# A change to a kernel

A Trainium2 kernel in raw Bass. Each change is traced through the code before it is run; then its result is given, and at the end why.

## The inputs

From the reference program:

~~~python
D_MODEL = 1024
BATCH = 1
SEQ = 256
DEPTH = 2
DEC_BATCH = 8
DEC_SEQ = 1
PAST_LEN = 2048
PAGE_SIZE = 128
D_A = D_MODEL // 2
D_B = D_MODEL // 2
CONV_A = 3
CONV_B = 31
D_IN = 3 * D_A + 2 * D_B
POOL_WINDOWS = (2, 4, 8, 16)
N_POOL = len(POOL_WINDOWS)
POOL_GROUP = D_MODEL // N_POOL
POOL_CTX = max(POOL_WINDOWS) - 1
D_FF = 2816
N_EXPERTS = 8
TOP_K = 2
D_FF_EXPERT = 3584
MOE_BLOCK = 128
N_EVEN = (DEPTH + 1) // 2
N_ODD = DEPTH // 2
EPS = 1e-6
kernel_name = "hybrid_conv_pool_moe_adaln_step"
_drawn_inputs = setup_inputs
def setup_inputs(seed: int = 0) -> dict:
    key = jax.random.key(seed)
    ks = jax.random.split(key, 32)
    f32 = jnp.float32
    nrm = lambda k, s, sc: jax.random.normal(k, s, f32) * sc
    D = D_MODEL
    return {
        "x_prompt": nrm(ks[0], (BATCH, SEQ, D), 1.0),
        "x_sample": nrm(ks[1], (DEC_BATCH, DEC_SEQ, D), 1.0),
        "state_a": nrm(ks[2], (N_EVEN, DEC_BATCH, CONV_A - 1, D_A), 1.0),
        "state_b": nrm(ks[3], (N_EVEN, DEC_BATCH, CONV_B - 1, D_B), 0.5),
        "state_c": nrm(ks[4], (N_ODD, DEC_BATCH, POOL_CTX, D), 1.0),
        "c_prompt": nrm(ks[5], (BATCH, D), 1.0),
        "c_sample": nrm(ks[6], (DEC_BATCH, D), 1.0),
        "w_ada": nrm(ks[7], (DEPTH, D, 6 * D), 0.5 * D ** -0.5),
        "b_ada": nrm(ks[8], (DEPTH, 6 * D), 0.02),
        "norm_mix": 1.0 + nrm(ks[9], (DEPTH, D), 0.02),
        "norm_ffn": 1.0 + nrm(ks[10], (DEPTH, D), 0.02),
        "norm_out": 1.0 + nrm(ks[11], (D,), 0.02),
        "w_in": nrm(ks[12], (N_EVEN, D, D_IN), D ** -0.5),
        "w_conv_a": nrm(ks[13], (N_EVEN, CONV_A, D_A), CONV_A ** -0.5),
        "w_conv_b": nrm(ks[14], (N_EVEN, CONV_B, D_B), CONV_B ** -0.5),
        "b_conv_b": nrm(ks[15], (N_EVEN, D_B), 0.02),
        "ln_b_g": 1.0 + nrm(ks[16], (N_EVEN, D_B), 0.02),
        "ln_b_b": nrm(ks[17], (N_EVEN, D_B), 0.02),
        "w_out": nrm(ks[18], (N_EVEN, D_A + D_B, D), (D_A + D_B) ** -0.5),
        "w_ffn_gate": nrm(ks[19], (N_EVEN, D, D_FF), D ** -0.5),
        "w_ffn_up": nrm(ks[20], (N_EVEN, D, D_FF), D ** -0.5),
        "w_ffn_down": nrm(ks[21], (N_EVEN, D_FF, D), D_FF ** -0.5),
        "w_pool": nrm(ks[22], (N_ODD, N_POOL, POOL_GROUP, POOL_GROUP), POOL_GROUP ** -0.5),
        "pool_scale": 1.0 + nrm(ks[23], (N_ODD, D), 0.1),
        "w_router": nrm(ks[24], (N_ODD, D, N_EXPERTS), D ** -0.5),
        "b_router": nrm(ks[25], (N_ODD, N_EXPERTS), 0.01),
        "w_exp_gate": nrm(ks[26], (N_ODD, N_EXPERTS, D, D_FF_EXPERT), D ** -0.5),
        "w_exp_up": nrm(ks[27], (N_ODD, N_EXPERTS, D, D_FF_EXPERT), D ** -0.5),
        "w_exp_down": nrm(ks[28], (N_ODD, N_EXPERTS, D_FF_EXPERT, D), D_FF_EXPERT ** -0.5),
    }
def setup_inputs(seed=0):
    import zlib
    import numpy as np
    out = dict(_drawn_inputs(seed))
    spreads = {}
    factors = {'norm_out': 22.027,
     'b_conv_b': 8.0,
     'ln_b_g': 24.739,
     'ln_b_b': 27.187,
     'norm_ffn': 5.357,
     'pool_scale': 9.843,
     'b_router': 8.0}
    for name, (base, spread) in spreads.items():
        noise = np.random.default_rng([zlib.crc32(name.encode()), seed]).standard_normal(out[name].shape)
        drawn = base * np.exp(spread * noise) if base else spread * noise
        out[name] = __import__('jax').numpy.asarray(drawn.astype(out[name].dtype))
    for name, factor in factors.items():
        out[name] = (out[name] * factor).astype(out[name].dtype)
    return out
~~~

## The kernel

This version passes the check below. Parts that the changes do not touch are left out, as marked.

~~~python
from contextlib import ExitStack
import concourse.bass as bass
from concourse import mybir
F32 = mybir.dt.float32
I32 = mybir.dt.int32
ALU = mybir.AluOpType
ACT = mybir.ActivationFunctionType
ENG = mybir.EngineType
AX_X = mybir.AxisListType.X
P = 128
D = 1024
DT = D // P
NP = 256
NS = 8
NT = NP + NS
# ... lines 16 to 19 left out
WINDOWS = (2, 4, 8, 16)
# ... lines 21 to 23 left out
NE = 8
# ... lines 25 to 27 left out
UNIT = 2048
RING = 14
BLK = 512
KH = 2
GRP = 32
WIDE = 160
SMALL = 64
BOTH = WIDE + SMALL
# ... lines 36 to 38 left out
MOST = {"large": WIDE // GRP, "small": SMALL // GRP}
# ... lines 40 to 43 left out
QUAD = 4
SPAN = DFE // QUAD
SPLIT = ((0, 512), (QUAD * 512, 384))
GMAX = BOTH // GRP
DQ = D // QUAD
DOWN_PARTS = (2, 2, 2, 2, 2, 2, 2, 2, 3, 3, 3, 3)
DOWN_UNITS = len(DOWN_PARTS)
HALVES = {"large": (0, 1), "small": (1, 0)}
PHASES = tuple((role, kind, HALVES[role][f])
               for kind, f in (("gate", 0), ("up", 0), ("gate", 1), ("up", 1), ("down", 0), ("down", 1)) for role in ROLES)
# ... lines 54 to 63 left out
def schedule():
# ... lines 65 to 67 left out
    for i, blk in enumerate(IN_ORDER):
# ... lines 69 to 76 left out
    steps += late[:2] + [("ssq", 1)] + late[2:6] + [("gate", 0), ("up", 0), ("new_ab",), ("gate", 1), ("up", 1)] + late[6:8]
    late = late[8:] + ada_steps(1, 1)
    for i in range(2, FFN_STEPS):
        steps += [("gate", i)] + late[:1] + [("up", i)] + late[1:3]
# ... lines 81 to 85 left out
def pair_loads():
    starts, at = [], 0
    for role, kind, half in PHASES:
        for i in DOWN_LOADS[half] if kind == "down" else range(DT):
            size = DOWN_PARTS[i] * D if kind == "down" else QUAD * SPLIT[half][1]
# ... lines 91 to 102 left out
def weight_stream(w_ada, w_in, w_out, w_gate, w_up, w_down, w_pool):
# ... lines 104 to 109 left out
    for step in schedule():
# ... lines 111 to 116 left out
        elif step[0] == "out":
            block(w_out[0][step[2] * DA:(step[2] + 1) * DA, :], step[1] * BLK)
        elif step[0] in ("gate", "up"):
            c0 = step[1] * BLK
            block((w_gate if step[0] == "gate" else w_up)[0], c0, min(BLK, DFF - c0))
    units.append((w_pool[0].rearrange("g (k p) n -> p (g k) n", p=P), 8, 256))
    return units
# ... lines 124 to 129 stand in the diff
def step_of(g, groups, most):
    return 1 + most - groups if g == groups - 1 else 1
def columns_of(role, g):
    return WIDE - (g + 1) * GRP if role == "large" else WIDE + g * GRP
def bank_uses():
    u = []
    turn = [0]
# ... lines 137 to 140 left out
    for step in schedule():
# ... lines 142 to 167 left out
        elif step[0] in ("gate", "up"):
# ... lines 169 to 184 left out
def build(nc, x_prompt, x_sample, state_a, state_b, state_c, c_prompt, c_sample, w_ada, b_ada, norm_mix,
# ... lines 186 to 192 left out
    plan, bank_total = bank_uses()
    with ExitStack() as ctx:
        def sb(name, shape, dt=F32):
            return ctx.enter_context(nc.sbuf_tensor(name, shape, dt))
        def sem(name):
            return ctx.enter_context(nc.semaphore(name))
        bank = [ctx.enter_context(nc.psum_tensor(f"bank{b}", [P, 512], F32)) for b in range(8)]
        filled = [sem(f"bank{b}_filled") for b in range(8)]
        emptied = [sem(f"bank{b}_emptied") for b in range(8)]
        ring = sb("ring", [P, RING, UNIT])
        ring_loaded = [sem(f"ring{s}_loaded") for s in range(RING)]
        expert_loaded = [sem(f"expert{s}_loaded") for s in range(LOAD_SEMS)]
        ring_used = sem("ring_used")
        ROWS = sb("ROWS", [P, 3072])
        HT = sb("HT", [P, DT * NT])
        BIG = sb("BIG", [P, FT * NT])
        MIX = sb("MIX", [P, 4224])
# ... lines 210 to 247 left out
        h_rows = cut(ROWS, 0, 3, D)
        xg = cut(HT, 0, DT, BOTH)
        sil = cut(MIX, 0, MOST["large"], 512)
        out_rows = cut(MIX, 0, GMAX, DQ)
        slot_row = cut(MIX, 2560, BOTH)
        hid_t = sb("hid_t", [P, 3328])
        new_c_rows = cut(hid_t, 0, 2, D)
        COND = sb("COND", [P, 2444])
# ... lines 256 to 260 left out
        before = cut(COND, 1220, P)
# ... lines 262 to 270 left out
        pick = [cut(MIX, 3936, BOTH), cut(HT, DT * BOTH, BOTH), cut(COND, 1792, BOTH)]
        out_gain = cut(hid_t, 0, D)
        posb = cut(BIG, 0, NE, NT)
        wgtb = cut(BIG, NE * NT, NE, NT)
        place = [cut(BIG, (2 * NE + g) * NT, NT) for g in range(GMAX - 1)] + [cut(COND, 1792 + BOTH, NT)]
# ... lines 276 to 289 left out
        slot_col = sb("slot_col", [P, 2, 2, MOST["large"]])
# ... lines 291 to 318 left out
        mask = sb("mask", [P, 3, NE])
        pm = sb("pm", [P, 3, 2 * NE])
        pmT = sb("pmT", [2 * NE, NT])
        pos_tab = sb("pos_tab", [P, 3, 2 * NE + 2])
        flag_f = sb("flag_f", [P, 2 * NE + 1])
        flag = sb("flag", [P, 2 * NE + 1], I32)
        pm_rows = nc.dram_tensor("pm_rows", [2 * NE, NT], F32).ap()
        s = {}
        def on(name):
            if name not in s:
                s[name] = sem(name)
            return s[name]
# ... lines 331 to 340 left out
        def window(eng, i, d0, d1):
            w, dst, src = WINDOWS[i], bufs[i % 2], bufs[(i + 1) % 2]
# ... lines 343 to 347 left out
        def head(i):
            w, here = WINDOWS[i], slice(2 * i, 2 * i + 2)
# ... lines 350 to 352 left out
        def difference(i):
            w, here = WINDOWS[i], slice(2 * i, 2 * i + 2)
# ... lines 355 to 387 left out
        def _(sp):
            sp.dma_start(c_rows[0:1, :], c_prompt).then_inc(on("c_loaded"), 16)
            sp.dma_start(c_rows[1:NC, :], c_sample).then_inc(on("c_loaded"), 16)
            def weights(n):
# ... lines 392 to 394 left out
                dst = ring[:, (n + SLOT0) % RING, 0:kn * cols].rearrange("p (k n) -> p k n", k=kn)
                sp.dma_start(dst, src).then_inc(ring_loaded[n % RING], 16)
# ... lines 397 to 423 left out
            ring_flat = ring[:].rearrange("p s n -> p (s n)")
            def pair_units(experts, base, first=False):
                for n, (role, kind, i, start, size) in enumerate(LOADS):
                    at = start % (RING * UNIT)
                    if first and n == DT:
                        sp.wait_ge(on("flags_ready"), 1)
# ... lines 430 to 441 left out
                    sp.dma_start(ring_flat[:, at:at + size], src).then_inc(expert_loaded[n % LOAD_SEMS], 16)
# ... lines 443 to 447 left out
            passes = sp.value_load(flag[0:1, 2 * NE:2 * NE + 1], min_val=1, max_val=2)
# ... lines 449 to 453 left out
            sp.dma_start(out_gain, norm_out.unsqueeze(0).to_broadcast([P, D])).then_inc(on("out_gain_loaded"), 16)
            for t in range(3):
                n = TILES[t][1]
                sp.wait_ge(on("y_made"), 2 * t + 2)
                dst = y_sample[:, 0, :] if t == 2 else y_prompt[0, t * P:(t + 1) * P, :]
                sp.dma_start(dst, y_rows[0:n, t, :]).then_inc(on("y_stored"), 16)
            sp.wait_ge(on("y_stored"), 3 * 16)
        @block.gpsimd
        def _(pool):
            g = nc.gpsimd
            chain = [0]
            def link(ins):
                chain[0] += 1
                ins.then_inc(on("pool_chain"), 1)
                pool.wait_ge(on("pool_chain"), chain[0])
# ... lines 469 to 473 left out
            g.memset(pos_tab[:], -1.0)
# ... lines 475 to 483 left out
            for i, w in enumerate(WINDOWS):
# ... lines 485 to 497 left out
            for j in range(QUAD):
                here, half = slot_i[j * GRP:(j + 1) * GRP, :], 2 * MOST["large"]
                link(g.iota(here[:, 0:half], [[CAPS[0], 2], [GRP, MOST["large"]]], base=GRP, channel_multiplier=-1))
                link(g.iota(here[:, half:2 * half], [[CAPS[1], 2], [GRP, MOST["large"]]], base=1, channel_multiplier=1))
            link(g.iota(count_i[:], [[1, 16]], base=1, channel_multiplier=0))
            g.tensor_copy(slot_col[:].rearrange("p r a b -> p (r a b)"), slot_i[:])
# ... lines 504 to 507 left out
            def sample_mod(n):
# ... lines 509 to 518 left out
                link(g.tensor_tensor(hs, xT[:, :, NP:NT], gain[:, n, :, 1:NC], ALU.mult))
                pool.wait_ge(on("rstd_ready"), n + 1)
                link(g.tensor_tensor(hs, hs, rstd[:, NP:NT].unsqueeze(1).to_broadcast([P, DT, NS]), ALU.mult))
                g.tensor_tensor(hs, hs, shift_of(n)[:, :, 1:NC], ALU.add).then_inc(on("hs_ready"), 1)
            def add_squares(n):
                for d in range(1, DT):
                    pool.wait_ge(on("sq_ready"), n * DT + d + 1)
                    ins = g.tensor_tensor(sq[:, 0, :], sq[:, 0, :], sq[:, d, :], ALU.add)
# ... lines 527 to 529 left out
            def pool_samples():
                pool.wait_ge(on("hs_ready"), 3)
                ends = diff[:, :, NP:NT]
                link(g.tensor_tensor(ends, hT[:, :, NP:NT], own_share[:].unsqueeze(2).to_broadcast([P, DT, NS]), ALU.mult))
                g.tensor_tensor(ends, ends, st_sum[:], ALU.add).then_inc(on("ends_ready"), 1)
            for n in range(4):
                if n in (1, 2):
                    add_squares(n)
                sample_mod(n)
                if n == 2:
                    pool_samples()
            pool.wait_ge(filled[plan["ssq3"][0]], plan["ssq3"][1])
            g.memset(h_rows[:, 2, :], 0.0).then_inc(on("rows_cleared"), 1)
            pool.wait_ge(filled[plan["pool7"][0]], plan["pool7"][1])
            g.iota(slot_row[:, 0:WIDE].bitcast(I32), [[-1, WIDE]], base=WIDE, channel_multiplier=0).then_inc(on("slots_i"), 1)
# ... lines 545 to 550 stand in the diff
            chain = [0]
            def link(ins):
                chain[0] += 1
                ins.then_inc(on("act_chain"), 1)
                act.wait_ge(on("act_chain"), chain[0])
            def wait_bank(label):
                b, n = plan[label]
                act.wait_ge(filled[b], n)
                return bank[b]
            def empty(label, ins):
                ins.then_inc(emptied[plan[label][0]], 1)
            def landed(label):
                act.wait_ge(emptied[plan[label][0]], plan[label][1])
# ... lines 564 to 567 left out
            act.dma_start(b_rt[:], b_router.to_broadcast([P, NE])).then_inc(on("router_loaded"), 16)
            for d in range(1, DT, 2):
                empty(f"x{d}", a.activation(xT[:, d, :], wait_bank(f"x{d}")[:, 0:NT], ACT.Copy))
# ... lines 571 to 594 left out
            for j in range(2):
                src = wait_bank(f"state_b{j}")[:, 0:480].rearrange("p (t b k) -> p t b k", t=2, b=NS)
                for t in range(2):
                    ins = a.activation(st_b[:, 2 * j + t, :, 0:KB - 1], src[:, t], ACT.Copy)
# ... lines 599 to 602 left out
            for t in range(CT):
                src = wait_bank("state_a")[:, 0:64].rearrange("p (t b k) -> p t b k", t=CT, b=NS)
                ins = a.activation(st_a[:, t, :, 0:KA - 1], src[:, t], ACT.Copy)
# ... lines 606 to 608 left out
            def ada_copy(layer, sb):
# ... lines 610 to 613 left out
                empty(label, a.activation(ada_part, wait_bank(label)[:], ACT.Copy))
# ... lines 615 to 620 left out
            for step in steps[steps.index(("in", IN_ORDER[0])):]:
# ... lines 622 to 633 left out
                elif step[1] == 1:
                    for t in range(CT):
                        label = f"in1_{t}"
                        empty(label, a.activation(a_c[:, t, :], wait_bank(label)[:, 0:NT], ACT.Copy))
# ... lines 638 to 654 left out
            def store_new_ab():
                for i, (label, rows, dst) in enumerate((
# ... lines 657 to 659 left out
                    empty(label, a.activation(new_rows[0:rows, i, :], wait_bank(label)[0:rows, :], ACT.Copy))
                    act.wait_ge(emptied[b], n)
                    act.dma_start(dst, new_rows[0:rows, i, :]).then_inc(on("new_stored"), 16)
                act.dma_start(state_c_rows[0:NS * CTX, :], state_c[0].rearrange("b k d -> (b k) d")).then_inc(on("state_c_loaded"), 16)
            for i in range(FFN_STEPS):
                for t in ffn_tiles(i):
                    empty(f"gate{t}", a.activation(hid0[:, t, :], wait_bank(f"gate{t}")[:, 0:NT], ACT.Silu))
# ... lines 667 to 672 left out
            for j in range(2):
                src = wait_bank(f"state_c{j}")[:, 0:480].rearrange("p (t b k) -> p (t b) k", t=4, b=NS)
                dst = st_c[:, 4 * j:4 * j + 4].rearrange("p t b k -> p (t b) k")
                empty(f"state_c{j}", a.activation(dst, src, ACT.Copy))
# ... lines 677 to 684 left out
            for j in range(2):
                label = f"new_c_prompt{j}"
                empty(label, a.activation(new_c_rows[0:CTX, 0, j * 512:(j + 1) * 512], wait_bank(label)[0:CTX, :], ACT.Copy))
            def rows(t):
                n = TILES[t][1]
                for h in range(2):
                    label = f"rows{t}{h}"
                    empty(label, a.activation(h_rows[0:n, t, h * 512:(h + 1) * 512], wait_bank(label)[0:n, :], ACT.Copy))
            rows(0)
            rows(1)
            act.wait_ge(on("centred_logits"), 1)
            a.activation(pr[:], lg[:], ACT.Exp).then_inc(on("exp_ready"), 1)
            act.wait_ge(on("rows_cleared"), 1)
            rows(2)
# ... lines 699 to 707 stand in the diff
                        cols = SPLIT[half][1]
                        for g in range(n):
                            act.wait_ge(on(f"{role}_gate_done"), p * 2 * most + (s * most + g + 1))
                            a.activation(hidT[role, half][g], bank[GATE_BANKS[role][g]][:, 0:cols],
                                         ACT.Silu).then_inc(on(f"{role}_silu"), step_of(g, n, most))
                take_batch(p + 1)
                act.wait_ge(on("large_out_done"), p + 1)
                for i in range(0, groups[0], 4):
                    n = min(2, groups[0] - i)
                    ins = a.activation(out_rows[:, i:i + n, :], bank[OUT_BANKS["large"][i // 2]][:, 0:n * DQ]
                                       .rearrange("p (t n) -> p t n", t=n), ACT.Copy)
                ins.then_inc(on("large_rows_ready"), 1)
                act.wait_ge(on("small_out_done"), p + 1)
                n, at = groups[1], MOST["large"]
                a.activation(out_rows[:, at:at + n, :], bank[OUT_BANKS["small"][0]][:, 0:n * DQ]
                             .rearrange("p (t n) -> p t n", t=n), ACT.Copy).then_inc(on("small_rows_ready"), 1)
            for j in range(2):
                landed(f"new_c_prompt{j}")
# ... lines 726 to 739 stand in the diff
                each_pair(act, ENG.Activation, "act", ps, pair_scalar)
            a.preload_act_table_set("natural_log_exp_and_others")
            for t in range(3):
                n = TILES[t][1]
                for h in range(2):
                    act.wait_ge(on("y_turned"), 2 * t + h + 1)
                    ins = a.activation(sil[0:n, 2 * t + h - (t == 2), :], bank[TAIL_BANKS[2 * t + h]][0:n, :], ACT.Square,
# ... lines 747 to 755 left out
        def _(dve):
            v = nc.vector
            chain = [0]
            def link(ins):
                chain[0] += 1
                ins.then_inc(on("dve_chain"), 1)
                dve.wait_ge(on("dve_chain"), chain[0])
            def wait_bank(label):
                b, n = plan[label]
                dve.wait_ge(filled[b], n)
                return bank[b]
            def empty(label, ins):
                ins.then_inc(emptied[plan[label][0]], 1)
            def landed(label):
                dve.wait_ge(emptied[plan[label][0]], plan[label][1])
            dve.sem_inc(on("x_updated"), DT)
# ... lines 772 to 778 left out
            def make_gain(n, norm):
                v.scalar_tensor_tensor(gain[:, n], scale_of(n), 1.0, norm.unsqueeze(2).to_broadcast([P, DT, NC]),
                                       ALU.add, ALU.mult).then_inc(on("gain_ready"), 1)
                dve.wait_ge(on("gain_ready"), n + 1)
            def add_ada(layer, sb):
                n = SUPERS * layer + sb + 1
                label = f"turn{layer}_{sb}"
                here = slice(16 * sb, 16 * sb + 16)
                src = wait_bank(label)[:].rearrange("p (f j c) -> p j f c", f=4, j=4)[:, :, :, 0:NC]
                empty(label, v.tensor_tensor(mod[:, layer, here, :].rearrange("p (j f) c -> p j f c", j=4), src,
                                             bada[:, layer, here].rearrange("p (j f) -> p j f", j=4).unsqueeze(3)
                                             .to_broadcast([P, 4, 4, NC]), ALU.add))
# ... lines 791 to 793 left out
            def scaled(n):
                for d in range(DT):
                    v.scalar_tensor_tensor(hT[:, d, 0:NP], xT[:, d, 0:NP], gain[:, n, d, 0:1], rstd[:, 0:NP],
                                           ALU.mult, ALU.mult).then_inc(on("scaled"), 1)
            def residual(d, src, g):
                v.scalar_tensor_tensor(xT[:, d, 0:NP], src[:, 0:NP], g[:, d, 0:1], xT[:, d, 0:NP], ALU.mult, ALU.add)
                return v.tensor_tensor(tmp8[:, d, :], src[:, NP:NT], g[:, d, 1:NC], ALU.mult)
            def add_samples():
                return v.tensor_tensor(xT[:, :, NP:NT], xT[:, :, NP:NT], tmp8[:], ALU.add)
            def block_residual(name, n, g):
                for d in range(DT):
                    label = f"{name}{d}"
                    src = wait_bank(label)
                    v.tensor_tensor(tmp8[:, d, :], src[:, NP:NT], g[:, d, 1:NC], ALU.mult).then_inc(on("samples_scaled"), 1)
                    empty(label, v.scalar_tensor_tensor(xT[:, d, 0:NP], src[:, 0:NP], g[:, d, 0:1], xT[:, d, 0:NP],
                                                        ALU.mult, ALU.add))
                    dve.wait_ge(on("samples_scaled"), (n - 1) * DT + d + 1)
                    v.tensor_tensor(xT[:, d, NP:NT], xT[:, d, NP:NT], tmp8[:, d, :], ALU.add).then_inc(on("x_ready"), 1)
# ... lines 812 to 819 left out
            link(v.tensor_tensor(prod_b[:, :, :, 0:last], st_b[:, :, :, 0:last],
                                 v_conv_b[:, :, 0:last].unsqueeze(2).to_broadcast([P, CT, NS, last]), ALU.mult))
# ... lines 822 to 836 left out
            v.tensor_tensor(yb[:, :, NP:NT], yb[:, :, NP:NT], prod_b[:, :, :, last], ALU.add).then_inc(on("conv_b_samples"), 1)
            def mixer_a():
# ... lines 839 to 846 left out
                for k in range(KA):
                    for t in range(CT):
                        src, tap, dst = up_a[:, t, k:k + NP], v_conv_a[:, t, k:k + 1], a_c[:, t, 0:NP]
# ... lines 850 to 857 left out
                v.tensor_reduce(a_c[:, :, NP:NT], tmp_a, AX_X, ALU.add).then_inc(on("mixer_a_done"), 1)
# ... lines 859 to 880 left out
            for t in range(CT):
                label = f"in0_{t}"
                empty(label, v.tensor_tensor(mixed[t], wait_bank(label)[:, 0:NT], a_c[:, t, :], ALU.mult))
# ... lines 884 to 894 left out
            for t in range(CT):
                v.tensor_tensor(yb[:, t, :], yb[:, t, :], rstd[:], ALU.mult).then_inc(on("ln_scaled"), 1)
# ... lines 897 to 899 left out
            for i in range(FFN_STEPS):
                for t in ffn_tiles(i):
                    label = f"up{t}"
                    src = wait_bank(label)
                    gb, gn = plan[f"gate{t}"]
                    dve.wait_ge(emptied[gb], gn)
                    empty(label, v.tensor_tensor(hid0[:, t, :], src[:, 0:NT], hid0[:, t, :], ALU.mult))
# ... lines 907 to 910 left out
            link(v.tensor_tensor(gate_s[:], gate_of(2), v_scale.unsqueeze(2).to_broadcast([P, DT, NC]), ALU.mult))
            for j in range(2):
                b, n = plan[f"state_c{j}"]
                dve.wait_ge(emptied[b], n)
            for i, w in enumerate(WINDOWS):
                st = st_c[:, 2 * i:2 * i + 2, :, CTX - (w - 1):].rearrange("p t b k -> p (t b) k")
                ins = v.tensor_reduce(st_sum[:, 2 * i:2 * i + 2, :].rearrange("p t b -> p (t b)"), st, AX_X, ALU.add)
            link(ins)
            v.tensor_tensor(st_sum[:], st_sum[:], st_share[:].unsqueeze(2).to_broadcast([P, DT, NS]), ALU.mult)
# ... lines 920 to 951 left out
            brt = b_rt[:].unsqueeze(1).to_broadcast([P, 2, NE])
            dve.wait_ge(on("router_loaded"), 2 * 16)
            v.tensor_tensor(lg[:, 0:2, :], src[:, 0:2 * NE].rearrange("p (t e) -> p t e", e=NE), brt, ALU.add)
            empty("logits", v.tensor_tensor(lg[0:NS, 2, :], src[0:NS, 2 * NE:3 * NE], b_rt[0:NS, :], ALU.add))
            landed("logits")
            wide3 = stat[:].unsqueeze(2).to_broadcast([P, 3, NE])
# ... lines 958 to 960 left out
            for t in range(3):
                mine = lg[:, t, :].unsqueeze(2).to_broadcast([P, NE, NE])
                other = lg[:, t, :].unsqueeze(1).to_broadcast([P, NE, NE])
                ins = v.tensor_tensor(beats[:, t, :, 1, :], other, mine, ALU.is_equal)
                v.tensor_tensor(beats[:, t, :, 0, :], other, mine, ALU.is_gt)
            link(ins)
            link(v.tensor_tensor(beats[:, :, :, 1, :], beats[:, :, :, 1, :],
                                 tri[:].unsqueeze(1).to_broadcast([P, 3, NE, NE]), ALU.mult))
            link(v.tensor_reduce(mask[:].rearrange("p t e -> p (t e)"),
                                 beats.rearrange("p t e a f -> p (t e) (a f)"), AX_X, ALU.add))
            v.scalar_tensor_tensor(mask[:], mask[:], 2.0, valid[:], ALU.is_lt, ALU.mult).then_inc(on("mask_ready"), 1)
            dve.wait_ge(on("mask_ready"), 1)
            dve.wait_ge(on("exp_ready"), 1)
            link(v.tensor_tensor(pr[:], pr[:], mask[:], ALU.mult))
            link(v.tensor_reduce(stat[:], pr[:], AX_X, ALU.add))
# ... lines 976 to 983 stand in the diff
            link(v.tensor_tensor(rank[:], keys[:, 1, :], lead[:], ALU.add))
            mine = rank[:].unsqueeze(2).to_broadcast([P, NE, NE])
            other = rank[:].unsqueeze(1).to_broadcast([P, NE, NE])
            v.tensor_tensor(beats[:, 0, :, 0, :], other, mine, ALU.is_gt)
            link(v.tensor_tensor(beats[:, 0, :, 1, :], other, mine, ALU.is_equal))
            link(v.tensor_tensor(beats[:, 0, :, 1, :], beats[:, 0, :, 1, :], tri[:], ALU.mult))
            link(v.tensor_reduce(rank[:], beats[:, 0].rearrange("p e a f -> p e (a f)"), AX_X, ALU.add))
            link(v.tensor_tensor(order, rank[:].unsqueeze(1).to_broadcast([P, NE, NE]),
                                 rank_at[:].unsqueeze(2).to_broadcast([P, NE, NE]), ALU.is_equal))
            link(v.tensor_tensor(moved[:, 0:2], keys[:].unsqueeze(2).to_broadcast([P, 2, NE, NE]),
                                 order.unsqueeze(1).to_broadcast([P, 2, NE, NE]), ALU.mult))
            link(v.tensor_reduce(sorted_keys[:], moved[:, 0:2], AX_X, ALU.add))
# ... lines 996 to 998 left out
            link(v.tensor_tensor(excess[:], excess[:], fits[:].unsqueeze(1).to_broadcast([P, 2, NE]), ALU.is_gt))
            link(v.tensor_tensor(excess[:], excess[:], forms[:].unsqueeze(1).to_broadcast([P, 2, NE]), ALU.mult))
            v.tensor_reduce(flag_f[:, 0:NE].rearrange("p (a j) -> p a j", a=2),
                            excess[:].rearrange("p a (j r) -> p a j r", r=2), AX_X, ALU.add)
            v.tensor_copy(flag_f[:, NE:2 * NE], sorted_keys[:, 0, :])
            link(v.tensor_scalar(flag_f[:, 2 * NE:2 * NE + 1], stat[:, 0:1], 0.0, 1.0, ALU.is_gt, ALU.add))
            v.tensor_copy(flag[:], flag_f[:]).then_inc(on("flags_ready"), 1)
            link(v.tensor_tensor(moved, pm[:].rearrange("p t (a e) -> p (t a) e", a=2).unsqueeze(2)
                                 .to_broadcast([P, 6, NE, NE]), order.unsqueeze(1).to_broadcast([P, 6, NE, NE]), ALU.mult))
            v.tensor_reduce(pm_sorted.rearrange("p t (a e) -> p (t a) e", a=2), moved, AX_X,
                            ALU.add).then_inc(on("pm_ready"), 1)
            dve.wait_ge(on("pm_ready"), 1)
# ... lines 1011 to 1024 stand in the diff
            dve.wait_ge(on("flags_ready"), 1)
            passes = dve.value_load(flag[0:1, 2 * NE:2 * NE + 1], min_val=1, max_val=2)
            def blocks_of(prod, cols):
                return prod.rearrange("p (j b i) -> p j i b", j=QUAD, b=GRP)
            def pair_vector(p, j, groups):
# ... lines 1030 to 1041 stand in the diff
                        cols = SPLIT[half][1]
                        for g in range(n):
                            dve.wait_ge(on(f"{role}_silu"), p * 2 * most + (s * most + g + 1))
                            dve.wait_ge(on(f"{role}_up_done"), p * 2 * most + (s * most + g + 1))
                            here, prod = hidT[role, half][g], bank[GATE_BANKS[role][g]][:, 0:cols]
                            v.tensor_tensor(prod, prod, here, ALU.mult).then_inc(on(f"{role}_hid"), step_of(g, n, most))
                            dve.wait_ge(on(f"{role}_hid"), p * 2 * most + (s * most + g + 1))
                            v.transpose(here, blocks_of(prod, cols)).then_inc(on(f"{role}_hidT"), step_of(g, n, most))
                dve.wait_ge(on("large_out_done"), p + 1)
                n = min(2, groups[0] - 2)
                v.tensor_copy(out_rows[:, 2:2 + n, :], bank[OUT_BANKS["large"][1]][:, 0:n * DQ]
                              .rearrange("p (t n) -> p t n", t=n)).then_inc(on("large_rows_ready"), 1)
                for h in range(2):
                    for i in range(QUAD):
                        dve.wait_ge(on("scattered"), p * DT + (h * QUAD + i + 1))
                        residual(2 * i + h, bank[PLACE_BANKS[h][i]], gate_of(3)).then_inc(on("x_updated"), 1)
                dve.wait_ge(on("x_updated"), p * DT + 2 * DT)
                add_samples().then_inc(on("samples_added"), 1)
                dve.wait_ge(on("samples_added"), p + 1)
            pass_now = [None]
            dve.wait_ge(on("tables_spread"), 2 * 16)
            dve.wait_ge(on("new_stored"), 6 * 16)
            with dve.Fori(0, passes) as ps:
                pass_now[0] = ps
                each_pair(dve, ENG.DVE, "dve", ps, pair_vector)
            dve.wait_ge(on("out_gain_loaded"), 16)
            for t in range(3):
                n = TILES[t][1]
                dve.wait_ge(on("y_root"), t + 1)
                for h in range(2):
                    here = slice(h * 512, (h + 1) * 512)
                    v.scalar_tensor_tensor(y_rows[0:n, t, here], bank[TAIL_BANKS[2 * t + h]][0:n, :], out_root[0:n, t, 1:2],
                                           out_gain[0:n, here], ALU.mult, ALU.mult).then_inc(on("y_made"), 1)
        @block.tensor
        def _(pe):
            t_ = nc.tensor
            next_unit = [0]
            def claim(label):
                b, n = plan[label]
                if n > 1:
                    pe.wait_ge(emptied[b], n - 1)
                return bank[b]
            def fill(label, ins):
                ins.then_inc(filled[plan[label][0]], 1)
            def unit():
# ... lines 1087 to 1090 left out
                return ring[:, (n + SLOT0) % RING, 0:kn * cols].rearrange("p (k n) -> p k n", k=kn)
# ... lines 1092 to 1094 left out
            def turn(out, in_, rows):
                return t_.transpose(out, in_, ident[0:rows, 0:rows])
            def cond():
# ... lines 1098 to 1103 left out
                pe.wait_ge(emptied[plan["cond"][0]], plan["cond"][1])
# ... lines 1105 to 1111 left out
            def x_tile(d):
# ... lines 1113 to 1115 left out
                for t, (c0, n) in enumerate(TILES):
# ... lines 1117 to 1163 left out
            def ada_turn(layer, sb):
                acc, label = f"acc{layer}_{sb}", f"turn{layer}_{sb}"
                pe.wait_ge(emptied[plan[acc][0]], plan[acc][1])
# ... lines 1167 to 1202 left out
            def hid0_ready(k):
                bk, n = plan[f"up{k}"]
                pe.wait_ge(emptied[bk], n)
            def ya_ready(k):
                for t in range(k + 1):
                    bk, n = plan[f"in0_{t}"]
                    pe.wait_ge(emptied[bk], n)
# ... lines 1210 to 1221 left out
            for step in schedule():
# ... lines 1223 to 1252 left out
                elif kind in ("gate", "up"):
                    gemm([f"{kind}{t}" for t in ffn_tiles(step[1])], h_tile, DT,
                         h_ready(1) if (kind, step[1]) == ("gate", 0) else None)
# ... lines 1256 to 1265 left out
            def new_c(what, c0, n):
                for j in range(2):
                    label = f"new_c_{what}{j}"
                    b = claim(label)
                    for t in range(4):
                        ins = t_.transpose(b[0:n, t * P:(t + 1) * P], hT[:, 4 * j + t, c0:c0 + n], ident[:])
# ... lines 1272 to 1278 left out
            for d in range(DT):
# ... lines 1280 to 1283 left out
                for k in range(2):
                    ins = t_.matmul(b[:, 0:NT], w[:, 2 * g + k, (d % 2) * P:(d % 2 + 1) * P], diff[:, 2 * g + k, :],
# ... lines 1286 to 1292 left out
            def keep_on(times):
                for _ in range(times):
                    t_.matmul(bank[0][:, 0:P], ident[:], ones[:], start=True, stop=True, skip_group_check=True)
            b0, n0 = plan["rows00"]
            pe.wait_ge(emptied[b0], n0 - 1)
            keep_on(10)
# ... lines 1299 to 1301 left out
            for k in range(DT):
                pe.wait_ge(on("h_ready"), 3 * DT + k + 1)
                ins = t_.matmul(b[0:NE, 0:NT], router[:, k, :], hT[:, k, :], start=(k == 0), stop=(k == DT - 1))
            fill("logits_t", ins)
            def rows(t):
                c0, n = TILES[t]
                for h in range(2):
                    label = f"rows{t}{h}"
                    b = claim(label)
                    for k in range(4):
                        ins = t_.transpose(b[0:n, k * P:(k + 1) * P], hT[:, 4 * h + k, c0:c0 + n], ident[:])
# ... lines 1313 to 1315 left out
            pe.wait_ge(emptied[bt], nt)
            b = claim("logits")
            for t, (c0, n) in enumerate(TILES):
# ... lines 1319 to 1324 left out
            t_.matmul(b[:, 0:3 * NE], before[:], mask[:].rearrange("p t e -> p (t e)"), start=True, stop=False,
                      skip_group_check=True)
            for r in range(3):
                n = 3 - r
                ins = t_.matmul(b[:, (r + 1) * NE:4 * NE].rearrange("p (a e) -> p a e", a=n), ones[:],
                                mask[:, r, :].unsqueeze(1).to_broadcast([P, n, NE]), start=False, stop=(r == 2),
                                skip_group_check=True)
# ... lines 1332 to 1359 stand in the diff
                def load(parts):
                    n = next_load[0]
                    next_load[0] += 1
                    _, _, _, start, size = LOADS[n]
                    at = start % (RING * UNIT)
                    pe.wait_ge(expert_loaded[n % LOAD_SEMS], p * 64 + 16 * (n // LOAD_SEMS + 1))
                    return n, ring_flat[:, at:at + size].rearrange("p (k n) -> p k n", k=parts)
                def bank_free(role, kind, s, g):
                    most = MOST[role]
                    if kind == "up":
                        pe.wait_ge(on(f"{role}_silu"), p * 2 * most + (s * most + g + 1))
                    elif s:
                        pe.wait_ge(on(f"{role}_hidT"), p * 2 * most + (g + 1))
                    else:
                        pe.wait_ge(on("x_updated"), p * DT + (GATE_BANKS[role][g] + 1))
                        if GATE_BANKS[role][g] in GATHER_BANKS:
                            pe.wait_ge(on("xg_ready"), p * 4 + (GATE_BANKS[role][g] + 1))
# ... lines 1377 to 1383 stand in the diff
                            if k == 0:
                                bank_free(role, kind, s, g)
                            c0 = columns_of(role, g)
                            for i in range(QUAD):
                                ins = t_.matmul(bank[GATE_BANKS[role][g]][i * GRP:(i + 1) * GRP, 0:cols],
                                                xg[:, k, c0:c0 + GRP], w[:, :, i * cols // QUAD:(i + 1) * cols // QUAD],
                                                start=(k == 0), stop=(k == DT - 1))
                                if n and g == 0 and i == 0:
                                    ins.then_inc(ring_used, 1)
                            if k == DT - 1:
                                ins.then_inc(on(f"{role}_{kind}_done"), step_of(g, groups, MOST[role]))
# ... lines 1395 to 1403 stand in the diff
                        parts = DOWN_PARTS[u]
                        n, w = load(parts)
                        first, last = u == DOWN_LOADS[half][0] and not s, u == DOWN_LOADS[half][-1] and s
                        for jj in range(parts):
                            c0 = (2 * u + jj if half == 0 else 3 * (u - 8) + jj) * GRP
                            for g in range(groups):
                                b = bank[OUT_BANKS[role][g // 2]]
                                for i in range(QUAD):
                                    ins = t_.matmul(b[i * GRP:(i + 1) * GRP, (g % 2) * DQ:(g % 2 + 1) * DQ],
                                                    hidT[role, half][g][:, c0:c0 + GRP], w[:, jj, i * DQ:(i + 1) * DQ],
                                                    start=bool(first and jj == 0 and g % 2 == 0),
                                                    stop=bool(last and jj == parts - 1), skip_group_check=True)
# ... lines 1416 to 1419 left out
                def place_part(role, h, frees=False):
                    groups = count[role]
                    for g in range(groups):
                        at = g + (L if role == "small" else 0)
                        for i in range(QUAD):
                            ins = t_.matmul(bank[PLACE_BANKS[h][i]][:, 0:NT],
                                            out_rows[i * GRP:(i + 1) * GRP, at, h * P:(h + 1) * P],
                                            place[at][i * GRP:(i + 1) * GRP, :], start=(role == "large" and g == 0),
                                            stop=(role == "small" and g == groups - 1))
                            if frees and g == 0 and i == 0:
                                ins.then_inc(ring_used, 1)
                            if role == "small" and g == groups - 1:
                                ins.then_inc(on("scattered"), 1)
                def next_gather():
                    pe.wait_ge(on("small_hidT"), p * 2 * S + 2 * S)
                    gather(p + 1)
                def place_large_first_half():
                    pe.wait_ge(on("place_ready"), p * GMAX + GMAX)
                    pe.wait_ge(on("large_rows_ready"), p * 2 + 2)
                    pe.wait_ge(on("xg_ready"), (p + 1) * 4 + 4)
                    place_part("large", 0)
                for s in range(2):
                    for kind in ("gate", "up"):
                        for role in ROLES:
                            expand(role, kind, s)
                down("large", 0, {DOWN_LOADS[0][2]: next_gather})
                down("small", 0)
                down("large", 1)
                down("small", 1, {DOWN_LOADS[0][2]: place_large_first_half})
                pe.wait_ge(on("small_rows_ready"), p + 1)
                place_part("small", 0)
                place_part("large", 1, frees=True)
                place_part("small", 1)
            with pe.Fori(0, passes) as ps:
                each_pair(pe, ENG.PE, "pe", ps, pair_tensor)
            def turn_back(t, h, rows):
                c0, n = TILES[t]
                for k in rows:
                    ins = t_.transpose(bank[TAIL_BANKS[2 * t + h]][0:n, k * P:(k + 1) * P], xT[:, 4 * h + k, c0:c0 + n],
                                       ident[:])
                return ins
            for first, rows in enumerate(((0, 2), (1, 3))):
                pe.wait_ge(on("x_updated"), passes * (PAIRS * DT) + (first + 1) * QUAD)
# ... lines 1463 to 1467 left out
            pe.wait_ge(on("samples_added"), passes * PAIRS)
# ... lines 1469 to 1492 left out
~~~

## The check

Each version is built for the chip and then run in the instruction-level simulator with its race detector on. The run must end, and the outputs must be finite and agree with the reference within bounds. A version can fail by a data race, a semaphore race, a deadlock, NaN or inf, wrong values, a read of memory that it has not written, or a refusal by the build. The simulator fills memory that was never written with NaN and refuses most reads of bytes that still belong to an earlier tile. The race detector takes semaphore waits and drains, with what follows from them, as order. Queue order serves between TensorE's matmuls and transposes, except in the row-tile case below; on another engine it does not order a compute instruction's write after an earlier compute instruction's read, whatever the distance. It also counts as data races, when nothing orders them, two engines on one PSUM bank and 32-partition quadrant, reads included; two matmuls from different row tiles of one tiling mode into one bank and quadrant; and two Pool instructions in which different Q7 cores both read or both write the same 16 partitions, the cores being counted from each operand's start partition. A wait on an engine's compute instruction covers its earlier compute instructions. Most reads of SBUF or PSUM bytes last written under another tensor's name are refused, padding included.

## Change 1, to the kernel above

~~~diff
--- before.py
+++ after.py
@@ -124,6 +124,7 @@
 GATE_BANKS = {"large": (0, 1, 4, 5, 6), "small": (2, 3)}
 OUT_BANKS = {"large": (4, 5, 6), "small": (7,)}
 GATHER_BANKS = (0, 1, 2, 3)
+SMALL_BANK = 7
 PLACE_BANKS = ((0, 1, 2, 3), (4, 5, 6, 7))
 TAIL_BANKS = (0, 1, 2, 3, 4, 5)
 OUT0_BANKS = (3, 4, 5, 0, 6, 7, 2, 1)
@@ -545,6 +546,11 @@
             g.iota(slot_row[:, WIDE:BOTH].bitcast(I32), [[1, SMALL]], base=1, channel_multiplier=0).then_inc(on("slots_i"), 1)
             pool.wait_ge(on("slots_i"), 2)
             g.tensor_copy(slot_row, slot_row.bitcast(I32)).then_inc(on("slots_ready"), 1)
+            pool.wait_ge(on("slots_ready"), 1)
+            pool.wait_ge(on("positions_masked"), 1)
+            for t in range(3):
+                ins = g.tensor_scalar(pick[t][:, 0:WIDE], slot_row[:, 0:WIDE], pm[:, t, 0:1], None, ALU.is_equal)
+            ins.then_inc(on("pick_ready"), 1)
         @block.scalar
         def _(act):
             a = nc.scalar
@@ -699,9 +705,12 @@
             def take_batch(p):
                 for b in GATHER_BANKS:
                     act.wait_ge(on("gathered"), p * 4 + (b + 1))
-                    src = bank[b][:, 0:2 * BOTH].rearrange("p (t n) -> p t n", t=2)
-                    a.activation(xg[:, 2 * b:2 * b + 2, :], src, ACT.Copy).then_inc(on("xg_ready"), 1)
+                    src = bank[b][:, 0:2 * WIDE].rearrange("p (t n) -> p t n", t=2)
+                    a.activation(xg[:, 2 * b:2 * b + 2, 0:WIDE], src, ACT.Copy).then_inc(on("xg_ready"), 1)
             def pair_scalar(p, j, groups):
+                act.wait_ge(on("small_gathered"), p + 1)
+                a.activation(xg[:, :, WIDE:BOTH], bank[SMALL_BANK][:, 0:DT * SMALL].rearrange("p (t n) -> p t n", t=DT),
+                             ACT.Copy).then_inc(on("small_xg_ready"), 1)
                 for s in range(2):
                     for role, n in zip(ROLES, groups):
                         most, half = MOST[role], HALVES[role][s]
@@ -726,14 +735,14 @@
                 landed(f"new_c_sample{j}")
             act.dma_start(new_c_prompt[0, 0], new_c_rows[0:CTX, 0, :]).then_inc(on("new_stored"), 16)
             act.dma_start(new_c_sample[0, :, CTX - 1, :], new_c_rows[0:NS, 1, :]).then_inc(on("new_stored"), 16)
+            take_batch(0)
             act.wait_ge(on("pmT_ready"), 1)
             act.dma_start(pm_rows, pmT[:]).then_inc(on("pm_rows_stored"), 16)
-            take_batch(0)
             act.wait_ge(on("pm_rows_stored"), 16)
             for i, dst in enumerate((posb, wgtb)):
                 spread = pm_rows[i * NE:(i + 1) * NE, :].rearrange("e n -> (e n)").unsqueeze(0)
-                act.dma_start(dst.rearrange("p e n -> p (e n)"),
-                              spread.to_broadcast([P, NE * NT])).then_inc(on("tables_spread"), 16)
+                act.dma_start(dst[0:GRP].rearrange("p e n -> p (e n)"),
+                              spread.to_broadcast([GRP, NE * NT])).then_inc(on("tables_spread"), 16)
             act.wait_ge(on("flags_ready"), 1)
             passes = act.value_load(flag[0:1, 2 * NE:2 * NE + 1], min_val=1, max_val=2)
             with act.Fori(0, passes) as ps:
@@ -976,8 +985,9 @@
             link(v.scalar_tensor_tensor(stat[:], valid[:, :, 0], 1.0, stat[:], ALU.is_lt, ALU.add))
             link(v.reciprocal(stat[:], stat[:]))
             src = wait_bank("positions")
-            link(v.scalar_tensor_tensor(pm[:, :, 0:NE], src[:, 0:3 * NE].rearrange("p (t e) -> p t e", e=NE), 1.0,
-                                        mask[:], ALU.add, ALU.mult))
+            v.scalar_tensor_tensor(pm[:, :, 0:NE], src[:, 0:3 * NE].rearrange("p (t e) -> p t e", e=NE), 1.0,
+                                   mask[:], ALU.add, ALU.mult).then_inc(on("positions_masked"), 1)
+            dve.wait_ge(on("positions_masked"), 1)
             v.tensor_tensor(pm[:, :, NE:2 * NE], pr[:], wide3, ALU.mult)
             empty("positions", v.tensor_copy(keys[:, 1, :], src[:, 3 * NE:4 * NE]))
             landed("positions")
@@ -1011,14 +1021,18 @@
             v.tensor_copy(pos_tab[:, :, 0:NE], pm_sorted[:, :, 0:NE])
             link(v.tensor_tensor(pos_tab[:, :, NE:2 * NE], pm_sorted[:, :, 0:NE],
                                  caps[:].unsqueeze(1).to_broadcast([P, 3, NE]), ALU.subtract))
-            def pick_matrix(p):
+            def pick_large(p):
                 for t in range(3):
-                    for r, here in enumerate((slice(0, WIDE), slice(WIDE, BOTH))):
-                        ins = v.tensor_scalar(pick[t][:, here], slot_row[:, here], pos_tab[:, t, bass.ds(p * 2 + r, 1)], None,
-                                              ALU.is_equal)
+                    ins = v.tensor_scalar(pick[t][:, 0:WIDE], slot_row[:, 0:WIDE], pos_tab[:, t, bass.ds(p * 2, 1)], None,
+                                          ALU.is_equal)
                 ins.then_inc(on("pick_ready"), 1)
+            def pick_small(p):
+                for t in range(3):
+                    ins = v.tensor_scalar(pick[t][:, WIDE:BOTH], slot_row[:, WIDE:BOTH], pos_tab[:, t, bass.ds(p * 2 + 1, 1)],
+                                          None, ALU.is_equal)
+                ins.then_inc(on("small_pick_ready"), 1)
             dve.wait_ge(on("slots_ready"), 1)
-            pick_matrix(0)
+            pick_small(0)
             empty("turned", v.tensor_copy(pmT[:], wait_bank("turned")[0:2 * NE, 0:NT]))
             landed("turned")
             dve.sem_inc(on("pmT_ready"), 1)
@@ -1030,12 +1044,18 @@
                 for r, (role, n) in enumerate(zip(ROLES, groups)):
                     i = j * 2 + r
                     for g in range(n):
-                        v.scalar_tensor_tensor(place[r * MOST["large"] + g], posb[:, bass.ds(i, 1), :].rearrange("p o n -> p (o n)"),
-                                               slot_col[:, r, bass.ds(pass_now[0], 1), g:g + 1].rearrange("p a b -> p (a b)"),
-                                               wgtb[:, bass.ds(i, 1), :].rearrange("p o n -> p (o n)"),
-                                               ALU.is_equal, ALU.mult).then_inc(on("place_ready"), step_of(g, n, MOST[role]))
+                        for q in range(QUAD):
+                            ins = v.scalar_tensor_tensor(place[r * MOST["large"] + g][q * GRP:(q + 1) * GRP, :],
+                                                         posb[0:GRP, bass.ds(i, 1), :].rearrange("p o n -> p (o n)"),
+                                                         slot_col[0:GRP, r, bass.ds(pass_now[0], 1), g:g + 1]
+                                                         .rearrange("p a b -> p (a b)"),
+                                                         wgtb[0:GRP, bass.ds(i, 1), :].rearrange("p o n -> p (o n)"),
+                                                         ALU.is_equal, ALU.mult)
+                        ins.then_inc(on("place_ready"), step_of(g, n, MOST[role]))
                 dve.wait_ge(on("gathered"), p * 4 + 4)
-                pick_matrix(p + 1)
+                pick_large(p + 1)
+                dve.wait_ge(on("small_gathered"), p + 1)
+                pick_small(p + 1)
                 for s in range(2):
                     for role, n in zip(ROLES, groups):
                         most, half = MOST[role], HALVES[role][s]
@@ -1332,28 +1352,41 @@
             fill("positions", ins)
             pe.wait_ge(emptied[0], bank_total[0])
             keep_on(10)
+            for bk in GATHER_BANKS:
+                pe.wait_ge(emptied[bk], bank_total[bk])
+            ring_flat = ring[:].rearrange("p s n -> p (s n)")
+            L, S = MOST["large"], MOST["small"]
+            def gather(p, banks=GATHER_BANKS):
+                pe.wait_ge(on("pick_ready"), p + 1)
+                for b in banks:
+                    for i in range(2):
+                        d = 2 * b + i
+                        for t in range(3):
+                            ins = t_.matmul(bank[b][:, i * WIDE:(i + 1) * WIDE], h_rows[:, t, d * P:(d + 1) * P],
+                                            pick[t][:, 0:WIDE], start=(i == 0 and t == 0), stop=(t == 2),
+                                            skip_group_check=True)
+                    ins.then_inc(on("gathered"), 1)
+            def gather_small(p):
+                pe.wait_ge(on("small_pick_ready"), p + 1)
+                pe.wait_ge(emptied[SMALL_BANK], bank_total[SMALL_BANK])
+                pe.wait_ge(on("x_updated"), p * DT + DT)
+                for d in range(DT):
+                    for t in range(3):
+                        ins = t_.matmul(bank[SMALL_BANK][:, d * SMALL:(d + 1) * SMALL], h_rows[:, t, d * P:(d + 1) * P],
+                                        pick[t][:, WIDE:BOTH], start=(d == 0 and t == 0), stop=(t == 2),
+                                        skip_group_check=True)
+                ins.then_inc(on("small_gathered"), 1)
+            gather(0, GATHER_BANKS[:3])
+            pe.wait_ge(on("flags_ready"), 1)
+            passes = pe.value_load(flag[0:1, 2 * NE:2 * NE + 1], min_val=1, max_val=2)
+            gather(0, GATHER_BANKS[3:])
             pe.wait_ge(on("pm_ready"), 1)
             b = claim("turned")
             for t, (c0, n) in enumerate(TILES):
                 ins = turn(b[0:2 * NE, c0:c0 + n], pm_sorted[0:n, t, :], n)
             fill("turned", ins)
-            keep_on(8)
-            for bk in range(7):
+            for bk in range(4, 7):
                 pe.wait_ge(emptied[bk], bank_total[bk])
-            ring_flat = ring[:].rearrange("p s n -> p (s n)")
-            L, S = MOST["large"], MOST["small"]
-            def gather(p):
-                pe.wait_ge(on("pick_ready"), p + 1)
-                for b in GATHER_BANKS:
-                    for i in range(2):
-                        d = 2 * b + i
-                        for t in range(3):
-                            ins = t_.matmul(bank[b][:, i * BOTH:(i + 1) * BOTH], h_rows[:, t, d * P:(d + 1) * P], pick[t][:],
-                                            start=(i == 0 and t == 0), stop=(t == 2), skip_group_check=True)
-                    ins.then_inc(on("gathered"), 1)
-            gather(0)
-            pe.wait_ge(on("flags_ready"), 1)
-            passes = pe.value_load(flag[0:1, 2 * NE:2 * NE + 1], min_val=1, max_val=2)
             def pair_tensor(p, j, groups):
                 next_load = [0]
                 count = dict(zip(ROLES, groups))
@@ -1377,7 +1410,11 @@
                 def expand(role, kind, s):
                     cols, groups = SPLIT[HALVES[role][s]][1], count[role]
                     for k in range(DT):
+                        if (role, kind, s, k) == ("large", "gate", 0, 4):
+                            gather_small(p)
                         n, w = load(QUAD)
+                        if (role, kind, s, k) == ("small", "gate", 0, 0):
+                            pe.wait_ge(on("small_xg_ready"), p + 1)
                         if (role, kind, s) == ("large", "gate", 0) and k % 2 == 0:
                             pe.wait_ge(on("xg_ready"), p * 4 + (k // 2 + 1))
                         for g in range(groups):
@@ -1395,9 +1432,6 @@
                 def down(role, s, between={}):
                     groups, most, half = count[role], MOST[role], HALVES[role][s]
                     pe.wait_ge(on(f"{role}_hidT"), p * 2 * most + 2 * most)
-                    if role == "small":
-                        pe.wait_ge(emptied[7], bank_total[7])
-                        pe.wait_ge(on("x_updated"), p * DT + DT)
                     for u in DOWN_LOADS[half]:
                         if u in between:
                             between[u]()
~~~

### Trace

1. The diff, in order.
- A constant `SMALL_BANK = 7`.
- Pool: three `tensor_scalar` into `pick[t][:, 0:WIDE]` from `slot_row` and `pm[:, t, 0:1]`, incrementing `pick_ready`.
- Act: `take_batch` copies 2*160 columns per bank into `xg[..., 0:WIDE]`. `pair_scalar` first copies bank 7 into `xg[:, :, WIDE:BOTH]` and raises `small_xg_ready`. `take_batch(0)` moves ahead of `pmT_ready`. The tables go to 32 partitions.
- DVE: `positions_masked` replaces a link. `pick_matrix` splits into `pick_large` and `pick_small`. `place` is built in four 32-partition pieces.
- PE: `gather` covers only the large columns and runs before `turned`; its bank waits become banks 0-3. `gather_small` is new. Banks 4-6 are waited for after `turned`. `expand` calls the small gather, and `down` loses two waits.

2. Does the Pool pick the right expert? The old first pick used `pos_tab[:, t, 0]`, which is the sorted first column; the new one uses `pm[:, t, 0:1]`, expert 0. In `pair_units` the wait is `if first and n == DT: sp.wait_ge(on("flags_ready"), 1)`, so the first eight large gate loads precede the sort and their expert must be fixed. `rank` adds `lead` to the keys before sorting. Expert 0 in front fits both; the fill of `lead` is left out.

3. Pool operands: SBUF fp32, all starting at partition 0, so each Q7 core keeps its own partitions. `slot_row` is waited for through `slots_ready`, and `pm[:, :, 0:NE]` through `positions_masked`. DVE then writes `pm[:, :, NE:2*NE]`, which is disjoint. `pick[1]` starts at HT column 1792, inside the old hT. PE's hT transposes precede the `positions` fill, which DVE awaited before `positions_masked`. The location of `moved` and `order` is left out.

4. `pick_ready` now has two writers. Pool gives the first count. DVE's `pick_large(1)` follows `gathered >= 4`, which follows PE's wait for count 1, so the increments are ordered. For p = 7, `pick_large(8)` reads column 16 and `pick_small(8)` column 17, both within the 18 columns preset to -1. This holds.

5. PSUM sizes: a large batch uses 2*160 = 320 columns and the small one 8*64 = 512, exactly one bank. `start` is set only on the first matmul of each bank. The Trainium skill's PSUM page says the later groups find clear bits and overwrite, which suits disjoint columns.

6. Does bank 7 collide? `gather_small(p)` waits for `emptied[7]` and `x_updated >= p*8+8`. The initial `sem_inc` of 8 meets p = 0; later the eighth residual, which reads bank 7, is included. Act reads after `small_gathered`, and PE waits for `small_xg_ready >= p+1` before the small gate, hence before `down("small")` writes bank 7. The two waits dropped from `down` are carried by `gather_small`.

7. Can the pair loop lock? At p = 0 DVE waits for `gathered >= 4`, writes the large pick, then waits for `small_gathered >= 1`. PE reaches `gather_small` at k = 4 needing only `small_pick_ready`, `emptied[7]` and `x_updated`, none of which depends on that DVE wait. Act's new first wait is likewise met without a silu. For p = 0, PE's `next_gather` needs `pick_ready >= 2`, already raised. The last pair repeats this with one higher index. No cycle appears in the loop.

8. WAR on xg and pick: `small_gathered` for p follows PE's earlier small expands in queue order, so Act may overwrite the small columns. Large columns are overwritten after `gathered`, which follows the large expands. Each pick half is rewritten only after its own gather count.

9. `place`: inputs come from partitions 0-31 and the output starts at 0, 32, 64, 96. Both SBUF tensor inputs start in one quadrant, which is what the VectorE page asks. `slot_i` is filled equally in each 32-row block, so `slot_col[0:GRP]` serves all four. Only partitions 0-31 of the tables are read, and those are written.

10. Next, the moved gather's sources. It reads `h_rows[:, t, ...]` for t = 0, 1, 2, written by Act in `rows(t)`. The old gather came after `for bk in range(7): pe.wait_ge(emptied[bk], bank_total[bk])`, so copies emptying banks 0-6 were finished. The new one waits only for banks 0-3 and `pick_ready`. What does `pick_ready` imply? Pool waited for `positions_masked`, whose DVE chain waited for `exp_ready`. In Act's order: `rows(0)`, `rows(1)`, the Exp, the wait for `rows_cleared`, then `rows(2)`. So `exp_ready` covers `rows(0)` and `rows(1)` but not `rows(2)`.

11. Does another line cover `rows(2)`? Pool's memset of `h_rows[:, 2, :]` precedes its pick, so the zeros are covered. `flags_ready` comes from DVE and adds nothing about Act after the Exp; in any case it is waited for only before bank 3. The only remaining cover is that `rows20` and `rows21` both sit in banks 0-3. `bank_uses` is left out there. `b0, n0 = plan["rows00"]` guards `keep_on`, which writes `bank[0]`, so `rows00` belongs to bank 0. The six row labels follow with `logits` near them; a rotation from 0 places the `rows(2)` labels around 4 to 6. Those banks are now waited for only after the gather and `turned`.

12. If so, at t = 2 PE reads `h_rows[0:128, 2, 0:128]` while Act may still write rows 0-7, with nothing ordering them. The detector would report it whether or not the copy happens to finish first.

13. The same move asks whether `turned` lies in banks 1-3; the new early wait would then need a count that only follows the gather. Bank 0 is excluded by the older `emptied[0]` wait. The assignment is left out and does not settle this.

14. Weighing: the pair loop, bank 7, picks and placement close. The weak place is the first gather's read of the sample rows, whose printed chain stops at the Exp before `rows(2)`. A data race on `h_rows` is the likeliest first failure; a pass requires the unseen plan to put both sample labels in banks 0-3, and a hang would require `turned` there.

Verdict before the run: it fails with a data race (chance of passing: 40 in 100).

### Result

The version failed with a data race.

~~~text
RaceCondition: Single-core race (core 0)
READ(ROWS) without proper synchronization with prior op WRITE(ROWS) which is Activation instruction #149, but this READ is only synchronized with Activation instructions through #148.
Prior Instruction I-2240 : ACT Activation wait:S[bank4_filled]>=19 out=[dt.float32@ROWS_set+2048:[[3072, 8], [1, 512]]] in=[dt.float32@bank4_set:[[512, 8], [1, 512]], 0, 1, 0] func=ActivationFunctionType.Copy  update:S[bank4_emptied]++1
Current Instruction I-6082 :  PE Matmult out=[dt.float32@bank0_set:[[512, 128], [1, 160]]] in=[dt.float32@COND_set+1792:[[2444, 128], [1, 160]], dt.float32@ROWS_set+2048:[[3072, 128], [1, 128]]] start_tensor_calc=False stop_tensor_calc=True tile_size=(128, 128) tile_position=(0, 0) 
~~~

## Trying a fix

Steps 10 to 12 found this fault. Prior I-2240, Activation #149, is `rows20` in bank 4, at `filled` count 19, writing ROWS column 2048. Current I-6082 is the first gather's PE read at t = 2, covered only through #148. `rows21` needs the same wait.

~~~diff
--- before.py
+++ after.py
@@ -1377,4 +1377,7 @@
                                         skip_group_check=True)
                 ins.then_inc(on("small_gathered"), 1)
+            for label in ("rows20", "rows21"):
+                bk, n = plan[label]
+                pe.wait_ge(emptied[bk], n)
             gather(0, GATHER_BANKS[:3])
             pe.wait_ge(on("flags_ready"), 1)
~~~

Both Act copies of the sample rows now precede every gather read. The waits count only those labels, already filled by PE, so they should end even if `turned` shares bank 4 or 5. I-6082 lay behind the waits for banks 0-3, which speaks against a lock there. The remaining risk is the earlier `take_batch(0)` and Pool pick overwriting HT, MIX or COND columns that left-out cuts such as `pm_sorted` may still use. Chance of passing: 77 in 100.

The patched version passed the check.

The pass confirms that order after `rows20` and `rows21` closes the race; the patched version was not run on a chip. It cures the fault: each copy's completion raises the count that PE awaits. Each awaited count also includes the bank's earlier uses, not only the label named. By the check's rule, a wait on Act's `rows21` copy also covers its earlier `rows20` copy, so the wait on `rows21` alone should be enough; that variant was not run. Given up is a little overlap: matmuls at t = 0 and 1 need neither copy, and banks 0 and 1 read only `rows20`'s half. The rest of the change stays.

## Why change 1 failed

A read needs a semaphore wait or a drain, or what follows from them, that covers the write; the rule comes from the check. Before the change `for bk in range(7)` stood ahead of the gather and covered the `rows20` copy out of bank 4. The bank of `rows21` is not printed, so that the same line covered its copy too is an inference.

On a chip the engines run in parallel and synchronize only through semaphores, as the Trainium skill's architecture page states, so the matmul could read the memset zeros for the sample rows: possible harm, not run.

The trace in hindsight. The forecast before the first run was right. Steps 10 and 11 decided it. The message confirms bank 4 for the first half of the sample rows; step 11's "around 4 to 6" rested on the left-out `bank_uses`, and the bank of `rows21` is still not printed. Steps 11 and 14 ask too much where they require both labels in banks 0-3: Act copies `rows21` after `rows20`, so a wait on `rows21` alone would have covered both. As the message reports cover only through #148, `rows21` was not in banks 0-3 either. Step 13's doubt about `turned` is settled by the pass: the patched version waits for the full counts of banks 0 to 3 before claiming `turned`, so `turned` cannot be in those banks. Step 2 and the left-out buffers in step 3 rested on unseen lines; the pass raises no objection there, in the simulator.

To carry over. When a consumer is moved ahead of a block of bank-emptied waits, list the SBUF data that those emptying copies wrote and the consumer reads, not only the banks the consumer reuses. Check that a remaining wait covers each such copy; a wait on a later compute instruction of the copying engine does.
